# A change to a kernel

A Trainium2 kernel in raw Bass. Each change is traced through the code before it is run; then its result is given, and at the end why.

## The inputs

From the reference program:

~~~python
D_MODEL = 1024
BATCH = 1
SEQ = 128
DEPTH = 2
DEC_BATCH = 1
DEC_SEQ = 128
PAST_LEN = 128
GRID_W = 64
N_HEADS = 8
KV_HEADS = 2
GROUP = N_HEADS // KV_HEADS
HEAD_DIM = 64
ATTN_WIDTH = N_HEADS * HEAD_DIM
KV_WIDTH = KV_HEADS * HEAD_DIM
Q_BLOCK = 128
ROPE_THETA = 10000.0
GLA_HEADS = 4
GLA_DK = 64
GLA_DV = 128
GLA_KW = GLA_HEADS * GLA_DK
GLA_VW = GLA_HEADS * GLA_DV
GLA_RANK = 16
GLA_GATE_NORM = 16.0
GLA_CHUNK = 16
N_EXPERTS = 16
N_GROUPS = 4
EXPERTS_PER_GROUP = N_EXPERTS // N_GROUPS
TOP_K = 2
D_EXPERT = 512
NORM_EPS = 1e-6
IN_SPLIT_WIDTHS = (ATTN_WIDTH, KV_WIDTH, KV_WIDTH, GLA_KW, GLA_KW, GLA_VW, GLA_VW, GLA_RANK, GLA_RANK, D_MODEL, D_MODEL)
IN_WIDTH = ATTN_WIDTH + 2 * KV_WIDTH + 2 * GLA_KW + 2 * GLA_VW + 2 * GLA_RANK + 2 * D_MODEL
kernel_name = 'hybrid_diffusion_gqa_gla_groupmoe_step'
_drawn_inputs = setup_inputs
def setup_inputs(seed: int = 0) -> dict:
    key = jax.random.key(seed)
    ks = jax.random.split(key, 26)
    f32 = jnp.float32
    nrm = lambda k, shape, s=1.0: jax.random.normal(k, shape, f32) * s
    return {
        'x_prompt': nrm(ks[0], (BATCH, SEQ, D_MODEL)),
        'x_sample': nrm(ks[1], (DEC_BATCH, DEC_SEQ, D_MODEL)),
        'cache_k': nrm(ks[2], (DEC_BATCH, DEPTH, PAST_LEN, KV_HEADS, HEAD_DIM)),
        'cache_v': nrm(ks[3], (DEC_BATCH, DEPTH, PAST_LEN, KV_HEADS, HEAD_DIM)),
        'state_gla': nrm(ks[4], (DEC_BATCH, DEPTH, 2, GLA_HEADS, GLA_DK, GLA_DV)),
        'c': nrm(ks[5], (DEC_BATCH, D_MODEL)),
        'c_ctx': nrm(ks[6], (D_MODEL,)),
        'norm1': 1.0 + nrm(ks[7], (DEPTH, D_MODEL), 0.02),
        'norm2': 1.0 + nrm(ks[8], (DEPTH, D_MODEL), 0.02),
        'w_ada': nrm(ks[9], (DEPTH, D_MODEL, 6 * D_MODEL), 0.5 * D_MODEL ** -0.5),
        'b_ada': nrm(ks[10], (DEPTH, 6 * D_MODEL), 0.02),
        'w_in': nrm(ks[11], (DEPTH, D_MODEL, IN_WIDTH), D_MODEL ** -0.5),
        'q_norm': 1.0 + nrm(ks[12], (DEPTH, HEAD_DIM), 0.02),
        'k_norm': 1.0 + nrm(ks[13], (DEPTH, HEAD_DIM), 0.02),
        'gla_w2': nrm(ks[14], (DEPTH, 2, GLA_RANK, GLA_KW), GLA_RANK ** -0.5),
        'gla_b': nrm(ks[15], (DEPTH, 2, GLA_KW), 0.1),
        'gla_norm': 1.0 + nrm(ks[16], (DEPTH, GLA_DV), 0.02),
        'w_pa': nrm(ks[17], (DEPTH, ATTN_WIDTH, D_MODEL), ATTN_WIDTH ** -0.5),
        'w_pb': nrm(ks[18], (DEPTH, GLA_VW, D_MODEL), GLA_VW ** -0.5),
        'w_out': nrm(ks[19], (DEPTH, D_MODEL, D_MODEL), D_MODEL ** -0.5),
        'router_w': nrm(ks[20], (D_MODEL, N_EXPERTS), D_MODEL ** -0.5),
        'router_bias': nrm(ks[21], (N_EXPERTS,), 0.01),
        'w_gate': nrm(ks[22], (DEPTH, N_EXPERTS, D_MODEL, D_EXPERT), D_MODEL ** -0.5),
        'w_up': nrm(ks[23], (DEPTH, N_EXPERTS, D_MODEL, D_EXPERT), D_MODEL ** -0.5),
        'w_down': nrm(ks[24], (DEPTH, N_EXPERTS, D_EXPERT, D_MODEL), D_EXPERT ** -0.5),
    }
def setup_inputs(seed=0):
    import zlib
    import numpy as np
    out = dict(_drawn_inputs(seed))
    spreads = {}
    factors = {'q_norm': 7.451, 'k_norm': 2.742, 'cache_k': 8.0, 'cache_v': 8.0}
    for name, (base, spread) in spreads.items():
        noise = np.random.default_rng([zlib.crc32(name.encode()), seed]).standard_normal(out[name].shape)
        drawn = base * np.exp(spread * noise) if base else spread * noise
        out[name] = __import__('jax').numpy.asarray(drawn.astype(out[name].dtype))
    for name, factor in factors.items():
        out[name] = (out[name] * factor).astype(out[name].dtype)
    return out
~~~

## The kernel

This version passes the check below. Parts that the changes do not touch are left out, as marked.

~~~python
from contextlib import ExitStack
import numpy as np
import concourse.bass as bass
from concourse import mybir
F32 = mybir.dt.float32
I32 = mybir.dt.int32
ALU = mybir.AluOpType
ACT = mybir.ActivationFunctionType
AX = mybir.AxisListType.X
P = 128
T = 128
S = 2
NT = S * T
LAYERS = 2
D = 1024
KT = D // P
HD = 64
HEADS = 8
KVH = 2
G = HEADS // KVH
ROPE_THETA = 10000.0
GRID_W = 64
GH = 4
DK = 64
DV = 128
RANK = 16
NE = 16
NG = 4
EPG = NE // NG
FE = 512
FT = FE // P
EPS = 1e-6
NEG = -3.0e38
Q0, K0, V0, GQ0, GK0, GV0, GG0, LR0, GA0, GB0 = 0, 512, 640, 768, 1024, 1280, 1792, 2304, 2336, 3360
IN_W = 4384
EXP_LN = "natural_log_exp_and_others"
RSQ = 5
SQUARES = 2 + KT
TMW = LR0
IN_UNITS = [(0, 512), (512, 512), (1024, 512), (1536, 512), (2048, 288)]
GATE_UNITS = [(GA0, 512), (GA0 + 512, 512), (GB0, 512), (GB0 + 512, 512)]
RING = 6
UNIT = 4096
ADA = 12
SLOTS = 64
PAIRS = NE // 2
MORE_PAIR = 4
MORE = (0, 1, 2)
LEVELS = 7
LV_COLS = LEVELS * T
KE_DVE = 2
D_W = LV_COLS + 2 * T
CONSTS = [("ident", P), ("ones", P), ("before", P), ("slot", SLOTS), ("cos", HD), ("sin", HD), ("order_g", NG),
          ("order_e", NE), ("dec_f", D_W), ("dec_b", D_W), ("mask", LV_COLS + T)]
PARAMS = [("cond", KT * S), ("b_ada", LAYERS * 48), ("norm1", LAYERS * KT), ("norm2", LAYERS * KT),
          ("bias_r", NE), ("w_r", KT * 32)]
LPARAMS = [("state", GH * DV), ("ck", P), ("cv", P), ("w2", 2 * GH * DK), ("qn", HD), ("kn", HD), ("gln", DV)]
def offsets(parts):
    at, out = 0, {}
    for name, n in parts:
        out[name] = (at, n)
        at += n
    return out, at
CO, CW = offsets(CONSTS)
C_LATE = CO["dec_f"][0]
PO, PW = offsets(PARAMS)
LO, LW = offsets(LPARAMS)
HOLE = ("none", 0)
def fill_list(l):
    gates = [("gate", c) for c in range(8)]
    ada = [("ada", a) for a in range(ADA)]
    pa = [("pa", m) for m in range(4)]
    if l + 1 < LAYERS:
        return gates + [ada[4], HOLE, pa[0], HOLE, pa[1], HOLE, ada[5], HOLE, pa[2], HOLE, pa[3], ada[6], ada[7], ada[8],
                        ada[9], ada[10], ada[11]]
    return gates + [HOLE, HOLE, ada[6], HOLE, pa[0], HOLE, pa[1], HOLE, pa[2], HOLE, pa[3], HOLE, ada[7], HOLE, ada[8],
                    ada[9]]
def early_units(l):
    return [4, 5] if l else []
def window(l):
    return [(l + 1, a) for a in range(4)] if l + 1 < LAYERS else [(l, ADA - 2), (l, ADA - 1)]
def ada_before_experts(l):
    return ADA * (l + 1) if l + 1 < LAYERS else ADA * (l + 1) - 2
EARLY = 1
def dense_order():
    out = [(0, "ada", a) for a in range(4)]
    for l in range(LAYERS):
        out += [(l, "ada", a) for a in early_units(l)]
        out += [(l, "in", n) for n in range(len(IN_UNITS))]
        for kind, n in fill_list(l):
            if kind == "ada" or (kind, n) == ("pa", 0):
                out.append((l, kind, n))
            elif kind == "gate" and n % 2 == 0:
                out.append((l, "gates", n // 2))
        out += [(l, "pb", 0), (l, "out", 0), (l, "out", 1)]
        out += [(ll, "ada", a) for ll, a in window(l)]
    return out
ORDER = dense_order()
PLACE = {key: n for n, key in enumerate(ORDER)}
BEFORE = [PLACE[(w[0], "ada", w[1])] + 1 for w in (window(l)[-1] for l in range(LAYERS))]
def build(nc, xT, consts, params, lparams, w_ada, w_in, w_pa, w_pb, w_out, w_gate, w_up, w_down,
          yT, new_k, new_v, new_state):
    ctx = ExitStack()
    with ctx:
        def sb(name, shape, dt=F32):
            return ctx.enter_context(nc.sbuf_tensor(name, shape, dt))
        def sem(name):
            return ctx.enter_context(nc.semaphore(name))
# ... lines 109 to 129 left out
        ps = ctx.enter_context(nc.psum_tensor("ps", [P, 8, 512], F32))
# ... lines 131 to 140 left out
        def C(name):
            at, n = CO[name]
            return cst[:, at:at + n]
        def PR(name):
            at, n = PO[name]
            return par[:, at:at + n]
        def LP(name):
            at, n = LO[name]
            return lpar[:, at:at + n]
        ident, ones = C("ident"), C("ones")
        BIG_RMS = (rs[:, :], qk2[:, 0, :, :].rearrange("p a t -> p (a t)"), qk2[:, 1, :, :].rearrange("p a t -> p (a t)"))
        QK_RMS = (sm[:, 32:52], sm[:, 64:84], sm[:, 84:104])
        GLA_RMS = (sm[:, 52:56], sm[:, 104:108], sm[:, 108:112])
# ... lines 154 to 157 left out
        tmf = tm[:, :, :].rearrange("p s n -> p (s n)")
        hg = tmf[:, 0:1024].rearrange("p (k n) -> p k n", k=KT)
        yy = tmf[:, 1024:2048]
        eg = tmf[:, 2048:2560].rearrange("p (a n) -> p a n", a=2)
        aa = tmf[:, 2560:3072].rearrange("p (a n) -> p a n", a=2)
        at_ = tmf[:, 3072:3584].rearrange("p (a n) -> p a n", a=FT)
# ... lines 164 to 174 left out
        moe_full = [[sem(f"moe_full{l}_{u}") for u in range(RING)] for l in range(LAYERS)]
        more_full = [[sem(f"more_full{l}_{u}") for u in MORE] for l in range(LAYERS)]
        cond_exp, cs_ready, zeroed = sem("cond_exp"), sem("cs_ready"), sem("zeroed")
        ada_rows, ada_copied, ada_cols, ada_mod = sem("ada_rows"), sem("ada_copied"), sem("ada_cols"), sem("ada_mod")
        sq_act, sq_dve, ssum, xr_ready = sem("sq_act"), sem("sq_dve"), sem("ssum"), sem("xr_ready")
        gain_ready = sem("gain_ready")
        var_ready, rsq_ready = sem("var_ready"), sem("rsq_ready")
        h_dve, h_act = sem("h_dve"), sem("h_act")
        proj, proj_copied, proj_lr, lr_copied = sem("proj"), sem("proj_copied"), sem("proj_lr"), sem("lr_copied")
        la_mm, la_min, la_ln, la_ready = sem("la_mm"), sem("la_min"), sem("la_ln"), sem("la_ready")
        gg_exp, gg_ready = sem("gg_exp"), sem("gg_ready")
        k_normed, qk_ready = sem("k_normed"), sem("qk_ready")
        att_t, att_copied = sem("att_t"), sem("att_copied")
        scored, maxed, exped, normed = sem("scored"), sem("maxed"), sem("exped"), sem("normed")
        prob_t, prob_copied, att_o, att_o_copied = sem("prob_t"), sem("prob_copied"), sem("att_o"), sem("att_o_copied")
        gate_mm, gate_exp, gate_sig = sem("gate_mm"), sem("gate_exp"), sem("gate_sig")
        g_t, g_copied, g_dec, g_exp = sem("g_t"), sem("g_copied"), sem("g_dec"), sem("g_exp")
        g_qe, g_ke, g_lev, g_st, g_o, g_o_copied = (sem("g_qe"), sem("g_ke"), sem("g_lev"), sem("g_st"), sem("g_o"),
                                                    sem("g_o_copied"))
        g_kt, g_kt_copied, g_sf_copied = sem("g_kt"), sem("g_kt_copied"), sem("g_sf_copied")
        g_normed, g_nt, g_nt_copied = sem("g_normed"), sem("g_nt"), sem("g_nt_copied")
        pa_mm, pa_used, pb_mm, merged = sem("pa_mm"), sem("pa_used"), sem("pb_mm"), sem("merged")
        out_mm, x_mid, x_done = sem("out_mm"), sem("x_mid"), sem("x_done")
        r_rows, r_copied, r_sum = sem("r_rows"), sem("r_copied"), sem("r_sum")
        r_log, r_exp_in, h2_t, h2_copied = sem("r_log"), sem("r_exp_in"), sem("h2_t"), sem("h2_copied")
        sel_ready, pos_mm, routed = sem("sel_ready"), sem("pos_mm"), sem("routed")
        def per_layer(name):
            return [sem(f"{name}{l}") for l in range(LAYERS)]
        m_onehot, m_gather, m_hg = per_layer("m_onehot"), per_layer("m_gather"), per_layer("m_hg")
        m_gwt, m_gwt_copied, m_sig = per_layer("m_gwt"), per_layer("m_gwt_copied"), per_layer("m_sig")
        m_gu = [[sem(f"m_gu{l}_{half}") for half in range(2)] for l in range(LAYERS)]
        m_dn = [[sem(f"m_dn{l}_{half}") for half in range(2)] for l in range(LAYERS)]
        m_act, m_at, m_at_copied = per_layer("m_act"), per_layer("m_at"), per_layer("m_at_copied")
        m_dy, m_y, m_scat, m_x = per_layer("m_dy"), per_layer("m_y"), per_layer("m_scat"), per_layer("m_x")
        kv_out, st_out, y_out = sem("kv_out"), sem("st_out"), sem("y_out")
        dve_step, act_step, pool_step = sem("dve_step"), sem("act_step"), sem("pool_step")
        def unit_src(key):
            _, kind, n = key
            l = key[0]
            rows = lambda w: w.rearrange("(k p) n -> p k n", p=P)
            if kind == "ada":
                return rows(w_ada[l])[:, :, n * 512:(n + 1) * 512]
            if kind in ("in", "gates"):
                at, w = (IN_UNITS if kind == "in" else GATE_UNITS)[n]
                return rows(w_in[l])[:, :, at:at + w]
            if kind == "out":
                return rows(w_out[l])[:, :, n * 512:(n + 1) * 512]
            return rows({"pa": w_pa, "pb": w_pb}[kind][l])
        def unit(key):
            n = PLACE[key]
            kts = 4 if key[1] in ("pa", "pb") else KT
            w = IN_UNITS[key[2]][1] if key[1] == "in" else UNIT // kts
            return ring[:, n % RING, 0:kts * w].rearrange("p (k n) -> p k n", k=kts), n
        def expert_space(l, u, in_more):
            if in_more and u in MORE:
                return (more[:, 0, :], more[:, 1, :], mixer[:, NT:NT + UNIT])[u]
            return ring[:, (BEFORE[l] + u) % RING, :]
        def gu_unit(l, half, e, in_more):
            return expert_space(l, 2 * half + e, in_more).rearrange("p (j k n) -> p j k n", j=2, k=KT)
        def down_unit(l, half):
            return expert_space(l, 4 + half, False).rearrange("p (e k n) -> p e k n", e=2, k=FT // 2)
        def used(n):
            l, kind, i = ORDER[n]
            return {"ada": (ada_rows, ADA * l + i + 1),
                    "in": (proj, 10 * l + 2 * i + 2),
                    "gates": (gate_mm, 8 * l + 2 * i + 2),
                    "pa": (pa_mm, 4 * l + 4), "pb": (pb_mm, 4 * l + 4), "out": (out_mm, KT * l + 4 * i + 4)}[kind]
        block = ctx.enter_context(nc.Block())
        @block.sync
        def _(sp):
            sp.dma_start(par[:, :], params).then_inc(in_p, 16)
            sp.dma_start(x[:, :, :], xT).then_inc(in_x, 16)
            sp.dma_start(cst[:, 0:C_LATE], consts[:, 0:C_LATE]).then_inc(in_c, 16)
            def expert_unit(l, pr, u, full, in_more=False):
                for j in range(2):
                    if u < 4:
                        hh, e = u // 2, u % 2
                        src = (w_gate, w_up)[j][l, bass.ds(pr * 2 + e, 1)].rearrange("o (k p) n -> p (o k) n", p=P)
                        src, dst = src[:, :, hh * 256:(hh + 1) * 256], gu_unit(l, hh, e, in_more)[:, j]
                    else:
                        src = w_down[l, bass.ds(pr * 2 + j, 1)].rearrange("o (k p) n -> p (o k) n", p=P)
                        src, dst = src[:, 2 * (u - 4):2 * (u - 4) + 2, :], down_unit(l, u - 4)[:, j]
                    sp.dma_start(dst, src).then_inc(full, 16)
            def pair(l, pr, waits, first=0):
                for u in range(first, RING):
                    sp.wait_ge(*waits[u])
                    expert_unit(l, pr, u, moe_full[l][u])
            def more_unit(l, u):
                expert_unit(l, MORE_PAIR, u, more_full[l][u], True)
            def expert_use(l, q):
                return [(m_gu[l][0], q + 1)] * 2 + [(m_gu[l][1], q + 1)] * 2 + [(m_dn[l][0], q + 1), (m_dn[l][1], q + 1)]
            def pass_end(l, q):
                m = len(MORE)
                pair(l, MORE_PAIR, expert_use(l, q + MORE_PAIR), m)
                pair(l, MORE_PAIR + 1, expert_use(l, q + MORE_PAIR)[:m] + expert_use(l, q + MORE_PAIR + 1)[m:])
                with sp.Fori(MORE_PAIR + 2, PAIRS) as pr:
                    pair(l, pr, expert_use(l, q + pr))
            n = 0
            for l in range(LAYERS):
                while n < BEFORE[l]:
                    dst, _ = unit(ORDER[n])
                    if n >= RING:
                        sp.wait_ge(*used(n - RING))
                    if l and n - BEFORE[l - 1] < RING:
                        sp.wait_ge(*expert_use(l - 1, passes * PAIRS)[n - BEFORE[l - 1]])
                    sp.dma_start(dst, unit_src(ORDER[n])).then_inc(dense_full[n % RING], 16)
                    n += 1
                    if n == RING:
                        sp.dma_start(cst[:, C_LATE:CW], consts[:, C_LATE:CW]).then_inc(in_d, 16)
                sp.wait_ge(merged, 4 * (l + 1))
                more_unit(l, 0)
                more_unit(l, 2)
                pair(l, 0, [used(n - RING + u) for u in range(RING)])
                sp.wait_ge(h2_t, 4 * (l + 1))
                more_unit(l, 1)
                with sp.Fori(1, MORE_PAIR) as pr:
                    pair(l, pr, expert_use(l, pr))
                pass_end(l, 0)
                sp.wait_ge(routed, l + 1)
                passes = sp.snap(sp.value_load(npass[0:1, l:l + 1], min_val=1, max_val=4))
                with sp.If(passes - 1):
                    with sp.Fori(1, passes) as pss:
                        sp.wait_ge(m_gu[l][1], pss * PAIRS)
                        for u in MORE:
                            more_unit(l, u)
                        with sp.Fori(0, MORE_PAIR) as pr:
                            pair(l, pr, expert_use(l, pss * PAIRS + pr))
                        pass_end(l, pss * PAIRS)
            sp.wait_ge(m_x[LAYERS - 1], passes * (4 * PAIRS))
            sp.dma_start(yT[:, 0:6, :], x[:, 0:6, :]).then_inc(y_out, 16)
# ... lines 305 to 308 left out
        def _(pe):
            def full(*key):
                w, n = unit(key)
                pe.wait_ge(dense_full[n % RING], 16 * (n // RING + 1))
                return w
            def ada_a(l, a):
                w = full(l, "ada", a)
                if l or a:
                    pe.wait_ge(ada_copied, l * ADA + a)
                for k in range(KT):
                    j = 32 * (k % 4)
                    mm = pe.matmul(ps[j:j + 32, 7, :], cs[:, k, :], w[:, k, :], start=k < 4, stop=k >= 4)
                mm.then_inc(ada_rows, 1)
            def ada_b(l, a):
                pe.wait_ge(ada_copied, l * ADA + a + 1)
                if l or a:
                    pe.wait_ge(ada_mod, l * ADA + a)
                for i in range(4):
                    mm = pe.transpose(ps[:, 6, i * P:(i + 1) * P], adarow[:, i * P:(i + 1) * P], ident)
                mm.then_inc(ada_cols, 1)
            def gate_chunk(l, c):
                w = full(l, "gates", c // 2)
                if l or c:
                    pe.wait_ge(gate_exp, l * 8 + c)
                for i in range(2):
                    m = (c % 2) * 2 + i
                    for k in range(KT):
                        mm = pe.matmul(ps[:, 5, i * NT:(i + 1) * NT], w[:, k, m * P:(m + 1) * P], h[:, k, :],
                                       start=k == 0, stop=k == KT - 1)
                mm.then_inc(gate_mm, 1)
# ... lines 339 to 351 left out
            def flush():
                while late:
                    ada_b(*late.pop())
            def fill(l):
                flush()
                if fills:
                    kind, n = fills.pop(0)
                    if kind == "ada":
                        ada_a(l, n)
                        late.append((l, n))
                    elif kind == "gate":
                        gate_chunk(l, n)
                    elif kind == "pa":
                        pa_chunk(l, n)
            def norm_sum(k0, k1):
                for k in range(k0, k1):
                    mm = pe.matmul(ps[:, 0, 0:NT], ones, h[:, k, :], start=k == 0, stop=k == KT - 1)
                if k1 == KT:
                    mm.then_inc(ssum, 1)
            def norm_sum_mid(l, k):
                pe.wait_ge(sq_act, SQUARES * l + 3 + k)
                norm_sum(k, k + 1)
# ... lines 374 to 376 left out
            for l in range(LAYERS):
# ... lines 378 to 469 left out
                def gla_in(i):
                    s, hh = i // GH, i % GH
                    n = 8 * l + i
                    if i:
# ... lines 474 to 476 left out
                    for j, at in enumerate((GQ0, GK0)):
                        for d in range(2):
                            mm = pe.matmul(ps[d * DK:(d + 1) * DK, 4, j * T:(j + 1) * T],
                                           tm[:, s, at + hh * DK:at + (hh + 1) * DK], ident, start=True, stop=True)
                    mm.then_inc(g_t, 1)
                    if i:
                        pe.wait_ge(g_exp, n)
                    last = ((512, 512, 0),) if s == 0 else ((512, 384, 0), (LV_COLS + T, T, 384))
                    for half, parts in enumerate((((0, 512, 0),), last)):
                        for at, w, to in parts:
                            for d, dec in enumerate((C("dec_f"), C("dec_b"))):
                                mm = pe.matmul(ps[d * DK:(d + 1) * DK, half, to:to + w],
                                               la[:, s, d * GH * DK + hh * DK:d * GH * DK + (hh + 1) * DK],
                                               dec[:, at:at + w], start=True, stop=True)
                    mm.then_inc(g_dec, 1)
# ... lines 492 to 503 left out
                def gla_keys(i):
                    pe.wait_ge(g_copied, 8 * l + i + 2)
                    pe.transpose(ps[:, 4, 384:512], kst[:, :], ident).then_inc(g_kt, 1)
                def gla_out(i):
                    s, hh = i // GH, i % GH
                    n = 8 * l + i
                    pe.wait_ge(g_st, n + 1)
# ... lines 511 to 513 left out
                    if s == 0:
                        pe.wait_ge(g_kt_copied, 4 * l + i + 1)
                    val = tm[:, s, GV0 + hh * DV:GV0 + (hh + 1) * DV]
                    mm = pe.matmul(ps[:, 4, 256:384], st[:, :], val, start=True, stop=s == 0)
                    if s:
                        mm = pe.matmul(ps[:, 4, 256:384], qin[:, :], LP("state")[:, hh * DV:(hh + 1) * DV],
                                       start=False, stop=True)
                    else:
# ... lines 522 to 553 left out
                for b in range(KT):
# ... lines 555 to 557 left out
                    for k in range(KT):
                        if b == 0 and k % 2 == 0:
                            pe.wait_ge(merged, 4 * l + k // 2 + 1)
                        mm = pe.matmul(ps[:, 4 + b % 4, (b // 4) * NT:(b // 4 + 1) * NT], w[:, k, (b % 4) * P:(b % 4 + 1) * P],
# ... lines 562 to 577 left out
                mm.then_inc(r_rows, 1)
                for b in range(4):
                    for j in range(4):
                        s, k = (4 * b + j) // KT, (4 * b + j) % KT
                        mm = pe.transpose(ps[:, 2 + b, j * P:(j + 1) * P], h[:, k, s * T:(s + 1) * T], ident)
                    mm.then_inc(h2_t, 1)
                    if b == 0:
                        pe.wait_ge(r_copied, l + 1)
                        for s in range(S):
                            mm = pe.transpose(ps[:, 1, NT + s * T:NT + (s + 1) * T], rrow[:, s * T:(s + 1) * T], ident)
                        mm.then_inc(r_log, 1)
                ada_b(*win[1])
                for w in win[2:3]:
                    ada_a(*w)
                pe.wait_ge(sel_ready, l + 1)
                sel = rt[:, 0, :, :]
                for s in range(S):
                    if s:
                        pe.matmul(ps[:, 1, 64 + NE:64 + 2 * NE], ones, sel[:, 0, :], start=True, stop=False)
                    pe.matmul(ps[:, 1, 64 + s * NE:64 + (s + 1) * NE], C("before"), sel[:, s, :], start=s == 0, stop=True)
                for s in range(S):
                    mm = pe.matmul(ps[:, 1, 128:128 + NE], ones, sel[:, s, :], start=s == 0, stop=s == 1)
                mm.then_inc(pos_mm, 1)
                if win[2:]:
                    ada_b(*win[2])
                    ada_a(*win[3])
                    ada_b(*win[3])
                pe.wait_ge(h2_copied, 4 * (l + 1))
                pe.wait_ge(routed, l + 1)
                passes = pe.snap(pe.value_load(npass[0:1, l:l + 1], min_val=1, max_val=4))
                for s_ in (m_gather[l], m_gwt[l], *m_gu[l], m_at[l], *m_dn[l], m_scat[l]):
                    pe.sem_inc(s_, 1)
                pe.wait_ge(ada_mod, ada_before_experts(l) + len(win))
                def gather(pss, pr, b):
                    if b == 0:
                        pe.wait_ge(m_onehot[l], pss * PAIRS + pr + 2)
                    for j in range(4):
                        for s in range(S):
                            k = 4 * b + j
                            mm = pe.matmul(ps[:, 4 + b, j * P:(j + 1) * P], h2tok[:, s, k * P:(k + 1) * P], gg[:, s, :],
                                           start=s == 0, stop=s == 1)
                    mm.then_inc(m_gather[l], 1)
                def turn_gates(q):
                    pe.wait_ge(m_gwt_copied[l], q + 1)
                    for s in range(S):
                        mm = pe.transpose(ps[:, 7, s * P:(s + 1) * P], gw[:, s, :], ident)
                    mm.then_inc(m_gwt[l], 1)
                def expert_pair(pss, pr, in_more=False, later=False, last=False):
                    q = pss * PAIRS + pr
                    for half in range(2):
                        pe.wait_ge(m_act[l], q * 2 + 1)
                        for e in range(2):
                            u = 2 * half + e
                            if u not in MORE:
                                pe.wait_ge(moe_full[l][u], q * 32 + 32)
                            elif in_more:
                                pe.wait_ge(more_full[l][u], pss * 32 + 32)
                            else:
                                loads = pr if later else pr + 1
                                pe.wait_ge(moe_full[l][u], pss * (32 * (PAIRS - 1)) + loads * 32)
                        for k in range(KT):
                            if half == 0 and k in (0, 4):
                                pe.wait_ge(m_hg[l], q * 2 + 2 + k // 4)
                            for e in range(2):
                                r = e * SLOTS
                                mm = pe.matmul(ps[r:r + SLOTS, half, :].rearrange("p (j n) -> p j n", j=2), hg[:, k, r:r + SLOTS],
                                               gu_unit(l, half, e, in_more)[:, :, k, :], start=k == 0, stop=k == KT - 1)
                        mm.then_inc(m_gu[l][half], 1)
                    pe.wait_ge(m_x[l], q * 4 + 1)
                    pe.wait_ge(m_y[l], q * 2 + 1)
                    def down(k, n):
                        for e in range(2):
                            r = e * SLOTS
                            mm = pe.matmul(ps[r:r + SLOTS, 2 + n, :], at_[:, k, r:r + SLOTS],
                                           down_unit(l, k // 2)[:, e, k % 2, n * 512:(n + 1) * 512],
                                           start=k == 0, stop=k == FT - 1)
                        return mm
                    for half in range(2):
                        pe.wait_ge(m_act[l], q * 2 + 2 + half)
                        pe.wait_ge(m_at_copied[l], q * 2 + 1 + half)
                        for j in range(2):
                            mm = pe.transpose(ps[:, 6, (2 * half + j) * P:(2 * half + j + 1) * P],
                                              aa[:, half, j * P:(j + 1) * P], ident)
                        mm.then_inc(m_at[l], 1)
                        if not last:
                            gather(pss, pr + 1, half)
                        pe.wait_ge(m_at_copied[l], q * 2 + 2 + half)
                        pe.wait_ge(moe_full[l][4 + half], q * 32 + 32)
                        if half == 0:
                            for k in range(2):
                                for n in range(2):
                                    mm = down(k, n)
                            mm.then_inc(m_dn[l][0], 1)
                        else:
                            for n in range(2):
                                down(2, n)
                                down(3, n).then_inc((m_dy[l], m_dn[l][1])[n], 1)
                    if not last:
                        turn_gates(q + 1)
                        pe.wait_ge(m_hg[l], q * 2 + 5)
                    pe.wait_ge(m_gwt_copied[l], q + 2)
                    for f in range(4):
                        if f % 2 == 0:
                            pe.wait_ge(m_y[l], q * 2 + 2 + f // 2)
                        if f >= 2:
                            pe.wait_ge(m_x[l], q * 4 + f)
                        for j in range(2):
                            k = 2 * f + j
                            mm = pe.matmul(ps[:, 4 + f % 2, j * NT:(j + 1) * NT], yy[:, k * P:(k + 1) * P], gwt,
                                           start=True, stop=True)
                        mm.then_inc(m_scat[l], 1)
                with pe.Fori(0, passes) as pss:
                    pe.wait_ge(m_x[l], pss * (PAIRS * 4) + 1)
                    for b in range(2):
                        gather(pss, 0, b)
                    turn_gates(pss * PAIRS)
                    with pe.Fori(0, MORE_PAIR) as pr:
                        expert_pair(pss, pr)
                    expert_pair(pss, MORE_PAIR, in_more=True)
                    with pe.Fori(MORE_PAIR + 1, PAIRS - 1) as pr:
                        expert_pair(pss, pr, later=True)
                    expert_pair(pss, PAIRS - 1, later=True, last=True)
        @block.scalar
        def _(act):
            steps = [0]
            def link(ins):
                steps[0] += 1
                ins.then_inc(act_step, 1)
                act.wait_ge(act_step, steps[0])
            def copy(out, in_, scale=1.0):
                return act.activation(out, in_, ACT.Copy, scale=scale)
            def inv_root(work, step):
                act.wait_ge(var_ready, step)
                link(act.activation(work[1], work[0], ACT.Ln))
                act.activation(work[1], work[1], ACT.Exp, scale=-0.5).then_inc(rsq_ready, 1)
            def squares(k0, k1):
                act.activation(h[:, k0:k1, :], x[:, k0:k1, :], ACT.Square).then_inc(sq_act, 1)
            def modulate(l, n):
                act.wait_ge(gain_ready, 2 * l + n + 1)
                for k in range(4, KT):
                    if k % 2 == 0:
                        act.wait_ge(xr_ready, 4 * (2 * l + n) + k - 3)
                    for s in range(S):
                        c = slice(s * T, (s + 1) * T)
                        ins = act.activation(h[:, k, c], h[:, k, c], ACT.Identity, bias=mod[:, l, 24 * n + k, s:s + 1],
                                             scale=modA[:, n, k, s:s + 1])
                    ins.then_inc(h_act, 1)
            def ada_copy(l, a):
                act.wait_ge(ada_rows, l * ADA + a + 1)
                if l or a:
                    act.wait_ge(ada_cols, l * ADA + a)
                copy(adarow[:, :], ps[:, 7, :]).then_inc(ada_copied, 1)
            def gate_copy(l, c):
                act.wait_ge(gate_mm, 8 * l + c + 1)
                if c == 0:
                    act.wait_ge(la_ready, 2 * l + 2)
                if c == 4:
                    act.wait_ge(gg_ready, l + 1)
                to = (sga if c < 4 else sgb)[:, 2 * (c % 4):2 * (c % 4) + 2, :]
                copy(to, ps[:, 5, :].rearrange("p (a n) -> p a n", a=2)).then_inc(gate_exp, 1)
            def gate_sigmoids(l):
                act.wait_ge(gate_exp, 8 * (l + 1))
                act.activation(sga[:, :, :], sga[:, :, :], ACT.Sigmoid)
                act.activation(sgb[:, :, :], sgb[:, :, :], ACT.Sigmoid).then_inc(gate_sig, 1)
                act.preload_act_table_set(EXP_LN)
            fills = []
            def fill(l):
                if fills:
                    kind, n = fills.pop(0)
                    if kind == "ada":
                        ada_copy(l, n)
                    elif kind == "gate":
                        gate_copy(l, n)
                    elif kind == "pa" and n == 0:
                        gate_sigmoids(l)
            act.preload_act_table_set(EXP_LN)
# ... lines 754 to 756 left out
            for l in range(LAYERS):
# ... lines 758 to 779 left out
                act.activation(sgb[:, 0:4, :].rearrange("p (s a) n -> p s (a n)", s=S), tm[:, :, GG0:LR0],
                               ACT.Sigmoid).then_inc(gg_exp, 1)
                act.preload_act_table_set(EXP_LN)
                for s in range(S):
# ... lines 784 to 832 left out
                def gla_kt(i):
                    if i < GH:
                        m = 4 * l + i
                        act.wait_ge(g_kt, m + 1)
                        if i:
                            act.wait_ge(g_o, 8 * l + i)
                        copy(lrt[:, 0:T], ps[:, 4, 384:512]).then_inc(g_kt_copied, 1)
                def gla_out(i):
                    s, hh = i // GH, i % GH
                    n = 8 * l + i
                    act.wait_ge(g_o, n + 1)
                    if s == 0:
                        if l and i == 0:
                            act.wait_ge(st_out, 16 * l)
                        copy(sfin[:, hh, :], ps[:, 4, 384:512]).then_inc(g_sf_copied, 1)
                    copy(tm[:, s, hh * DV:(hh + 1) * DV], ps[:, 4, 256:384]).then_inc(g_o_copied, 1)
                act.wait_ge(prob_t, 4 * (l + 1))
                act.wait_ge(att_o, 4 * (l + 1))
# ... lines 851 to 870 left out
                    squares(k, k + 1)
                inv_root(BIG_RMS, RSQ * l + 5)
                for w in window(l)[:2]:
                    ada_copy(*w)
                modulate(l, 1)
                act.wait_ge(r_rows, l + 1)
                copy(rrow, ps[:, 1, 0:NT]).then_inc(r_copied, 1)
                act.wait_ge(r_sum, l + 1)
                act.activation(rt[:, 1, :, :], rt[:, 1, :, :], ACT.Exp, scale=-1.0).then_inc(r_exp_in, 1)
                for b in range(4):
                    act.wait_ge(h2_t, 4 * l + b + 1)
                    copy(sgb[:, 2 * b:2 * b + 2, :], ps[:, 2 + b, :].rearrange("p (a n) -> p a n", a=2)).then_inc(h2_copied, 1)
                for w in window(l)[2:]:
                    ada_copy(*w)
                act.wait_ge(kv_out, 32 * (l + 1))
                act.wait_ge(routed, l + 1)
                passes = act.snap(act.value_load(npass[0:1, l:l + 1], min_val=1, max_val=4))
                for s_ in (m_hg, m_gwt_copied, m_sig, m_at_copied, m_y):
                    act.sem_inc(s_[l], 1)
                act.preload_act_table(ACT.Sigmoid)
                def gathered(q, b):
                    act.wait_ge(m_gather[l], q * 2 + 2 + b)
                    if b == 0:
                        act.wait_ge(m_gu[l][1], q + 1)
                    copy(hg[:, 4 * b:4 * b + 4, :], ps[:, 4 + b, :].rearrange("p (a n) -> p a n", a=4)).then_inc(m_hg[l], 1)
                def turned_gates(q):
                    act.wait_ge(m_gwt[l], q + 2)
                    act.wait_ge(m_scat[l], q * 4 + 1)
                    copy(gwt, ps[:, 7, 0:NT]).then_inc(m_gwt_copied[l], 1)
                def expert_pair(q, last):
                    for half in range(2):
                        act.wait_ge(m_gu[l][half], q + 2)
                        act.wait_ge(m_act[l], q * 2 + 1)
                        act.activation(eg[:, half, :], ps[:, half, 0:256], ACT.Sigmoid).then_inc(m_sig[l], 1)
                    for half in range(2):
                        act.wait_ge(m_at[l], q * 2 + 2 + half)
                        act.wait_ge(m_dn[l][half], q + 1)
                        copy(at_[:, 2 * half:2 * half + 2, :],
                             ps[:, 6, half * 256:(half + 1) * 256].rearrange("p (a n) -> p a n", a=2)
                             ).then_inc(m_at_copied[l], 1)
                        if not last:
                            gathered(q + 1, half)
                    for n in range(2):
                        act.wait_ge(*((m_dy[l], q + 1), (m_dn[l][1], q + 2))[n])
                        copy(yy[:, n * 512:(n + 1) * 512], ps[:, 2 + n, :]).then_inc(m_y[l], 1)
                    if not last:
                        turned_gates(q + 1)
                with act.Fori(0, passes) as pss:
                    for b in range(2):
                        gathered(pss * PAIRS, b)
                    turned_gates(pss * PAIRS)
                    with act.Fori(0, PAIRS - 1) as pr:
                        expert_pair(pss * PAIRS + pr, False)
                    expert_pair(pss * PAIRS + (PAIRS - 1), True)
        @block.vector
        def _(dve):
            steps = [0]
            def link(ins):
                steps[0] += 1
                ins.then_inc(dve_step, 1)
                dve.wait_ge(dve_step, steps[0])
            def rows(ap, shape):
                return ap.unsqueeze(1).to_broadcast(shape)
            def each(ap, shape):
                return ap.unsqueeze(len(shape) - 1).to_broadcast(shape)
            def inv_rms(work, n, src, step):
                v, y, t = work
                dve.tensor_scalar(v, src, 1.0 / n, EPS, ALU.mult, ALU.add).then_inc(var_ready, 1)
                dve.wait_ge(rsq_ready, step)
                link(dve.tensor_tensor(t, y, y, ALU.mult))
                link(dve.scalar_tensor_tensor(t, t, -0.5, v, ALU.mult, ALU.mult))
                link(dve.scalar_tensor_tensor(v, t, 1.5, y, ALU.add, ALU.mult))
            def one_over_one_plus(ap):
                link(dve.tensor_scalar(ap, ap, 1.0, None, ALU.add))
                link(dve.reciprocal(ap, ap))
            def squares():
                dve.tensor_tensor(h[:, 6:KT, :], x[:, 6:KT, :], x[:, 6:KT, :], ALU.mult).then_inc(sq_dve, 1)
            def gains(l, n):
                dve.wait_ge(ada_mod, l * ADA + (4 if n == 0 else 10))
                norm = PR("norm1" if n == 0 else "norm2")[:, l * KT:(l + 1) * KT]
                c = mod[:, l, 24 * n + 8:24 * n + 16, :]
                link(dve.tensor_scalar(modA[:, n, :, :], c, 1.0, None, ALU.add))
                dve.tensor_tensor(modA[:, n, :, :], modA[:, n, :, :], each(norm, [P, KT, S]),
                                  ALU.mult).then_inc(gain_ready, 1)
                dve.wait_ge(gain_ready, 2 * l + n + 1)
            def norm_sum(l, n):
                if l or n:
                    gains(l, n)
                dve.wait_ge(ssum, 2 * l + n + 1)
                inv_rms(BIG_RMS, D, ps[:, 0, 0:NT], RSQ * l + (1 if n == 0 else 5))
                for k in (4, 0, 6, 2):
                    dve.tensor_tensor(h[:, k:k + 2, :], x[:, k:k + 2, :], rows(rs[:, :], [P, 2, NT]),
                                      ALU.mult).then_inc(xr_ready, 1)
            def norm_mod(l, n):
                if not (l or n):
                    gains(l, n)
                dve.wait_ge(xr_ready, 4 * (2 * l + n + 1))
                for k in range(4):
                    for s in range(S):
                        c = slice(s * T, (s + 1) * T)
                        ins = dve.tensor_scalar(h[:, k, c], h[:, k, c], modA[:, n, k, s:s + 1],
                                                mod[:, l, 24 * n + k, s:s + 1], ALU.mult, ALU.add)
                    ins.then_inc(h_dve, 1)
            def ada_bias(l, a):
                dve.wait_ge(ada_cols, l * ADA + a + 1)
                b = PR("b_ada")[:, l * 48 + 4 * a:l * 48 + 4 * a + 4]
                m = mod[:, l, 4 * a:4 * a + 4, :]
                parts = ps[:, 6, :].rearrange("p (a q n) -> p a n q", a=4, q=4)[:, :, 0:S, :]
                link(dve.tensor_reduce(m, parts, AX, ALU.add))
                dve.tensor_tensor(m, m, each(b, [P, 4, S]), ALU.add).then_inc(ada_mod, 1)
            def merge_a(l, m):
                dve.wait_ge(gate_sig, l + 1)
                dve.wait_ge(pa_mm, 4 * l + m + 1)
                a = sga[:, 2 * m:2 * m + 2, :]
                dve.tensor_tensor(a, a, ps[:, 5, :].rearrange("p (a n) -> p a n", a=2), ALU.mult).then_inc(pa_used, 1)
            fills, late = [], []
            def fill(l):
                while late:
                    ada_bias(*late.pop())
                if fills:
                    kind, n = fills.pop(0)
                    if kind == "ada":
                        late.append((l, n))
                    elif kind == "pa":
                        merge_a(l, n)
# ... lines 996 to 1003 left out
            for l in range(LAYERS):
# ... lines 1005 to 1139 left out
                for k in range(KT):
                    dve.wait_ge(out_mm, KT * l + k + 1)
                    for s in range(S):
                        c, at = slice(s * T, (s + 1) * T), (k // 4) * NT + s * T
                        ins = dve.scalar_tensor_tensor(x[:, k, c], ps[:, 4 + k % 4, at:at + T], mod[:, l, 16 + k, s:s + 1],
                                                       x[:, k, c], ALU.mult, ALU.add)
# ... lines 1146 to 1163 left out
                def first_max(vals, flags, n, order):
                    link(dve.tensor_reduce(sm[:, 8:10], vals, AX, ALU.max))
                    link(dve.tensor_tensor(flags, vals, each(sm[:, 8:10], [P, S, n]), ALU.is_equal))
                    link(dve.tensor_tensor(flags, flags, rows(order, [P, S, n]), ALU.mult))
                    link(dve.tensor_reduce(sm[:, 8:10], flags, AX, ALU.max))
                    link(dve.tensor_tensor(flags, flags, each(sm[:, 8:10], [P, S, n]), ALU.is_equal))
# ... lines 1170 to 1183 left out
                for j in range(3):
                    ins = dve.tensor_scalar(sm[:, 9 + j:10 + j], sm[:, 8:9], float(SLOTS * (j + 1)), None, ALU.is_gt)
                link(ins)
                link(dve.tensor_reduce(sm[:, 12:13], sm[:, 9:12], AX, ALU.add))
# ... lines 1188 to 1190 left out
                                              sel, ALU.add, ALU.mult))
                link(dve.tensor_tensor(gates, score, sel, ALU.mult))
                link(dve.tensor_reduce(sm[:, 8:10], gates, AX, ALU.add))
                link(dve.reciprocal(sm[:, 8:10], sm[:, 8:10]))
                link(dve.tensor_tensor(gates, gates, each(sm[:, 8:10], [P, S, NE]), ALU.mult))
                for w in window(l)[2:]:
                    ada_bias(*w)
                dve.wait_ge(ada_mod, ada_before_experts(l) + len(window(l)))
                for s_ in (m_onehot, m_act, m_x):
                    dve.sem_inc(s_[l], 1)
                def onehots(pr, gathered):
                    if gathered is not None:
                        dve.wait_ge(m_gather[l], gathered * 2 + 1)
                        dve.wait_ge(m_gwt[l], gathered + 1)
                    for s in range(S):
                        for e in range(2):
                            at = posm[:, s, bass.ds(pr * 2 + e, 1)]
                            c = slice(e * SLOTS, (e + 1) * SLOTS)
                            dve.tensor_scalar(gg[:, s, c], C("slot"), at, None, ALU.is_equal)
                            ins = dve.tensor_scalar(gw[:, s, c], C("slot"), at, gates[:, s, bass.ds(pr * 2 + e, 1)],
                                                    ALU.is_equal, ALU.mult)
                    ins.then_inc(m_onehot[l], 1)
                dve.wait_ge(kv_out, 32 * (l + 1))
                onehots(0, None)
                dve.wait_ge(routed, l + 1)
                passes = dve.snap(dve.value_load(npass[0:1, l:l + 1], min_val=1, max_val=4))
                def activate(q):
                    for half in range(2):
                        dve.wait_ge(m_sig[l], q * 2 + 2 + half)
                        dve.wait_ge(m_at[l], q * 2 + 1)
                        gate, up, e = ps[:, half, 0:256], ps[:, half, 256:512], eg[:, half, :]
                        dve.tensor_tensor(e, e, gate, ALU.mult).then_inc(m_silu[l], 1)
                        dve.wait_ge(m_silu[l], q * 2 + 1 + half)
                        dve.tensor_tensor(aa[:, half, :], e, up, ALU.mult).then_inc(m_act[l], 1)
                def add_experts(q):
                    for f in range(4):
                        dve.wait_ge(m_scat[l], q * 4 + f + 2)
                        for j in range(2):
                            for s in range(S):
                                k, c = 2 * f + j, slice(s * T, (s + 1) * T)
                                ins = dve.scalar_tensor_tensor(
                                    x[:, k, c], ps[:, 4 + f % 2, j * NT + s * T:j * NT + (s + 1) * T],
                                    mod[:, l, 40 + k, s:s + 1], x[:, k, c], ALU.mult, ALU.add)
                        ins.then_inc(m_x[l], 1)
                with dve.Fori(0, passes) as pss:
                    with dve.Fori(0, PAIRS - 1) as pr:
                        q = pss * PAIRS + pr
                        onehots(pr + 1, q + 1)
                        activate(q)
                        add_experts(q)
                    dve.tensor_scalar(posm, posm, -float(SLOTS), None, ALU.add).then_inc(m_shift[l], 1)
                    dve.wait_ge(m_shift[l], pss + 1)
                    onehots(0, pss * PAIRS + PAIRS)
                    activate(pss * PAIRS + (PAIRS - 1))
                    add_experts(pss * PAIRS + (PAIRS - 1))
                dve.wait_ge(m_x[l], passes * (4 * PAIRS) + 1)
                dve.memset(sm[:, 0:1], 0.0).then_inc(x_done, 1)
        @block.gpsimd
        def _(pool):
            for l in range(LAYERS):
                if l:
# ... lines 1252 to 1280 left out
def side(eng, out, decay, vals, level, keys):
    half = P >> (level + 1)
    for d in range(2):
        r = slice(d * DK, (d + 1) * DK)
        right = (d + keys + 1) % 2
        def part(ap):
            v = ap.rearrange("p (b c n) -> p b c n", c=2, n=half)
            return v[:, :, right, :]
        ins = eng.tensor_tensor(part(out[r, level, :]), part(vals[r, :]), part(decay[r, level * T:(level + 1) * T]),
                                ALU.mult)
    return ins
def shape_constants():
    c = np.zeros((P, CW), np.float32)
    def put(name, v):
        at, n = CO[name]
        c[:, at:at + n] = v
# ... lines 1297 to 1302 left out
        half = P >> (v + 1)
# ... lines 1304 to 1311 left out
    put("before", u < t)
    put("slot", np.arange(1, SLOTS + 1)[None])
    inv = (np.float32(ROPE_THETA) ** (-np.arange(0, HD // 2, 2, dtype=np.float32) / np.float32(HD // 2))).astype(np.float32)
    row = (np.arange(T) // int(GRID_W)).astype(np.float32)[:, None] * inv
# ... lines 1316 to 1321 left out
def kernel(**inputs):
# ... lines 1323 to 1325 left out
    L = LAYERS
    def chan(v):
        v = v.reshape(v.shape[:-1] + (v.shape[-1] // P, P))
        return np.moveaxis(v, -1, 0)
# ... lines 1330 to 1341 left out
        def put(name, v, rows=P):
            at, n = LO[name]
            lparams[l, 0:rows, at:at + n] = v
# ... lines 1345 to 1361 left out
    args = [nc.dram_tensor(n, v.shape, F32, kind="ExternalInput").ap() for n, v in arrays.items()]
    args += [nc.dram_tensor(n, s, F32, kind="ExternalOutput").ap() for n, s in outs]
# ... lines 1364 to 1370 left out
~~~

## The check

Each version is built for the chip and then run in the instruction-level simulator with its race detector on. The run must end, and the outputs must be finite and agree with the reference within bounds. A version can fail by a data race, a semaphore race, a deadlock, NaN or inf, wrong values, a read of memory that it has not written, or a refusal by the build. The simulator fills memory that was never written with NaN and refuses most reads of bytes that still belong to an earlier tile. The race detector takes semaphore waits and drains, with what follows from them, as order. Queue order serves between TensorE's matmuls and transposes, except in the row-tile case below; on another engine it does not order a compute instruction's write after an earlier compute instruction's read, whatever the distance. It also counts as data races, when nothing orders them, two engines on one PSUM bank and 32-partition quadrant, reads included; two matmuls from different row tiles of one tiling mode into one bank and quadrant; and two Pool instructions in which different Q7 cores both read or both write the same 16 partitions, the cores being counted from each operand's start partition. A wait on an engine's compute instruction covers its earlier compute instructions. Most reads of SBUF or PSUM bytes last written under another tensor's name are refused, padding included.

## Change 1, to the kernel above

~~~diff
--- before.py
+++ after.py
@@ -14,6 +14,7 @@
 LAYERS = 2
 D = 1024
 KT = D // P
+KH = KT // 2
 HD = 64
 HEADS = 8
 KVH = 2
@@ -202,6 +203,7 @@
             return [sem(f"{name}{l}") for l in range(LAYERS)]
         m_onehot, m_gather, m_hg = per_layer("m_onehot"), per_layer("m_gather"), per_layer("m_hg")
         m_gwt, m_gwt_copied, m_sig = per_layer("m_gwt"), per_layer("m_gwt_copied"), per_layer("m_sig")
+        m_rows = per_layer("m_rows")
         m_gu = [[sem(f"m_gu{l}_{half}") for half in range(2)] for l in range(LAYERS)]
         m_dn = [[sem(f"m_dn{l}_{half}") for half in range(2)] for l in range(LAYERS)]
         m_act, m_at, m_at_copied = per_layer("m_act"), per_layer("m_at"), per_layer("m_at_copied")
@@ -229,8 +231,8 @@
             if in_more and u in MORE:
                 return (more[:, 0, :], more[:, 1, :], mixer[:, NT:NT + UNIT])[u]
             return ring[:, (BEFORE[l] + u) % RING, :]
-        def gu_unit(l, half, e, in_more):
-            return expert_space(l, 2 * half + e, in_more).rearrange("p (j k n) -> p j k n", j=2, k=KT)
+        def gu_unit(l, kh, e, in_more):
+            return expert_space(l, 2 * kh + e, in_more).rearrange("p (j k n) -> p j k n", j=2, k=KH)
         def down_unit(l, half):
             return expert_space(l, 4 + half, False).rearrange("p (e k n) -> p e k n", e=2, k=FT // 2)
         def used(n):
@@ -248,9 +250,9 @@
             def expert_unit(l, pr, u, full, in_more=False):
                 for j in range(2):
                     if u < 4:
-                        hh, e = u // 2, u % 2
+                        kh, e = u // 2, u % 2
                         src = (w_gate, w_up)[j][l, bass.ds(pr * 2 + e, 1)].rearrange("o (k p) n -> p (o k) n", p=P)
-                        src, dst = src[:, :, hh * 256:(hh + 1) * 256], gu_unit(l, hh, e, in_more)[:, j]
+                        src, dst = src[:, kh * KH:(kh + 1) * KH, :], gu_unit(l, kh, e, in_more)[:, j]
                     else:
                         src = w_down[l, bass.ds(pr * 2 + j, 1)].rearrange("o (k p) n -> p (o k) n", p=P)
                         src, dst = src[:, 2 * (u - 4):2 * (u - 4) + 2, :], down_unit(l, u - 4)[:, j]
@@ -262,7 +264,7 @@
             def more_unit(l, u):
                 expert_unit(l, MORE_PAIR, u, more_full[l][u], True)
             def expert_use(l, q):
-                return [(m_gu[l][0], q + 1)] * 2 + [(m_gu[l][1], q + 1)] * 2 + [(m_dn[l][0], q + 1), (m_dn[l][1], q + 1)]
+                return [(m_rows[l], q + 1)] * 2 + [(m_gu[l][1], q + 1)] * 2 + [(m_dn[l][0], q + 1), (m_dn[l][1], q + 1)]
             def pass_end(l, q):
                 m = len(MORE)
                 pair(l, MORE_PAIR, expert_use(l, q + MORE_PAIR), m)
@@ -605,7 +607,7 @@
                 pe.wait_ge(h2_copied, 4 * (l + 1))
                 pe.wait_ge(routed, l + 1)
                 passes = pe.snap(pe.value_load(npass[0:1, l:l + 1], min_val=1, max_val=4))
-                for s_ in (m_gather[l], m_gwt[l], *m_gu[l], m_at[l], *m_dn[l], m_scat[l]):
+                for s_ in (m_gather[l], m_gwt[l], m_rows[l], *m_gu[l], m_at[l], *m_dn[l], m_scat[l]):
                     pe.sem_inc(s_, 1)
                 pe.wait_ge(ada_mod, ada_before_experts(l) + len(win))
                 def gather(pss, pr, b):
@@ -624,10 +626,10 @@
                     mm.then_inc(m_gwt[l], 1)
                 def expert_pair(pss, pr, in_more=False, later=False, last=False):
                     q = pss * PAIRS + pr
-                    for half in range(2):
-                        pe.wait_ge(m_act[l], q * 2 + 1)
+                    pe.wait_ge(m_act[l], q * 2 + 1)
+                    for kh in range(2):
                         for e in range(2):
-                            u = 2 * half + e
+                            u = 2 * kh + e
                             if u not in MORE:
                                 pe.wait_ge(moe_full[l][u], q * 32 + 32)
                             elif in_more:
@@ -635,14 +637,20 @@
                             else:
                                 loads = pr if later else pr + 1
                                 pe.wait_ge(moe_full[l][u], pss * (32 * (PAIRS - 1)) + loads * 32)
-                        for k in range(KT):
-                            if half == 0 and k in (0, 4):
-                                pe.wait_ge(m_hg[l], q * 2 + 2 + k // 4)
-                            for e in range(2):
-                                r = e * SLOTS
-                                mm = pe.matmul(ps[r:r + SLOTS, half, :].rearrange("p (j n) -> p j n", j=2), hg[:, k, r:r + SLOTS],
-                                               gu_unit(l, half, e, in_more)[:, :, k, :], start=k == 0, stop=k == KT - 1)
-                        mm.then_inc(m_gu[l][half], 1)
+                        pe.wait_ge(m_hg[l], q * 2 + 2 + kh)
+                        for half in range(2):
+                            for kk in range(KH):
+                                k = kh * KH + kk
+                                for e in range(2):
+                                    r = e * SLOTS
+                                    mm = pe.matmul(ps[r:r + SLOTS, half, :].rearrange("p (j n) -> p j n", j=2),
+                                                   hg[:, k, r:r + SLOTS],
+                                                   gu_unit(l, kh, e, in_more)[:, :, kk, half * 256:(half + 1) * 256],
+                                                   start=k == 0, stop=k == KT - 1)
+                            if kh:
+                                mm.then_inc(m_gu[l][half], 1)
+                        if kh == 0:
+                            mm.then_inc(m_rows[l], 1)
                     pe.wait_ge(m_x[l], q * 4 + 1)
                     pe.wait_ge(m_y[l], q * 2 + 1)
                     def down(k, n):
~~~

### Trace

1. The diff, hunk by hunk:
   - `KH = KT // 2` = 4, a Python constant.
   - `m_rows` is a new semaphore per layer.
   - `gu_unit(l, kh, e, ...)` picks slot `2 * kh + e` and views its 4096 floats as j=2, k=4, n=512. It was k=8, n=256.
   - `expert_unit` loads rows `kh*KH:(kh+1)*KH` at all 512 columns. It loaded all rows at 256 columns.
   - `expert_use` has units 0 and 1 wait on `m_rows` where they waited on `m_gu[l][0]`.
   - The PE preset list gains `m_rows[l]`.
   - In `expert_pair` the `m_act` wait is issued once. The loops become kh, half, kk, e, over PSUM banks 0 and 1, `hg` and units 0 to 3. `m_rows` rises after kh=0, and `m_gu` rises per half during kh=1.

2. Sizes and shapes of the load. The view holds 2*4*512 = 4096 = `UNIT`, so it fills `ring[:, slot, :]`, `more[:, 0/1, :]` and `mixer[:, NT:NT+UNIT]` exactly, as 2*8*256 did. The source is `[P, 8, 512]`, since FE = 512. Sliced at kh=1 it is rows 4:8, `[P, 4, 512]`. The destination `gu_unit(...)[:, j]` is also `[P, 4, 512]`. Both innermost runs are contiguous, 2 KiB per row tile. The partitions come from dim 0 on the SBUF side. Load shapes agree.

3. Do the matmuls read the matching weights? For kh=1, kk=2, k is 6. The load put source row tile 4+2 = 6 at index 2 of unit 2+e. The stationary operand is `hg[:, 6, r:r+64]`. The moving operand `[:, :, kk, half*256:(half+1)*256]` has shape `[P, 2, 256]`: gate columns of that half, then up columns. The output `ps[r:r+64, half, :]` viewed as j=2, n=256 puts gate at 0:256 and up at 256:512. ScalarE reads `ps[:, half, 0:256]` as gate, and DVE takes 256:512 as up. For k=0, kh=0, kk=0 and for k=7, kh=1, kk=3 the same mapping holds. Each of the 8 row tiles is used once per half, in ascending k, so the sums are the former ones.

4. Two groups are now open at once, bank 0 and bank 1. Could one start clear the other's bits? `start=k == 0` fires at kh=0, half=0 on bank 0 and at kh=0, half=1 on bank 1. The Trainium skill's PSUM page limits the cleared region to the one 2 KiB bank and the quadrants written. Bank 1's start therefore leaves bank 0's bits set, and k=4 adds to them. Within one bank, e=0 writes partitions 0 to 63 and e=1 writes 64 to 127, disjoint quadrants, each with its own start. All operands span 128 contraction rows, so no second row tile exists. Output width is 512 fp32, one bank. This closes.

5. The single `m_act` wait. `m_act` starts at 1 through the DVE `sem_inc` and gains 2 per pair. `wait_ge(m_act, q*2+1)` at q=3 asks for 7 = 1 + 6, both halves of pairs 0 to 2. Each DVE `activate` follows `m_sig`, so the ScalarE reads of banks 0 and 1 are also covered. Bank 1 is now written earlier than before, but that threshold already covered both banks. For the first trip, bank 1 held routing results. The `routed` wait and the `m_onehot` wait in `gather` come ahead; DVE issues `onehots` after computing `gates`, whose linked steps follow its reads of the positions. This closes too.

6. When ScalarE reads bank 0, may PE still write it? `m_gu[0]` now rises after kh=1, half=0, k=7, e=1. The remaining matmuls, kh=1 half=1, write bank 1 only. ScalarE waits `m_gu[l][0] >= q+2`: at q=0 that is 2, preset 1 plus one. For half 1 it waits `m_gu[l][1] >= 2`, after the last bank-1 matmul. DVE reads bank 0 after `m_sig`. Different banks do not collide.

7. `hg` availability. `m_hg` has preset 1 and gains 2 per pair. kh=0 waits `q*2+2`, covering tiles 0:4; kh=1 waits `q*2+3`, covering tiles 4:8. At q=7 these are 16 and 17, as the old `k // 4` form gave. kh=0, half=1 rereads tiles 0:4, still present: the overwrite in `gathered(q+1, 0)` needs `m_gu[l][1] >= q+2`, which rises after every `hg` read of pair q.

8. Are units 0 and 1 overwritten too early? All their reads lie in kh=0, both halves. `m_rows` is attached outside the half loop, to the half=1, kk=3, e=1 matmul. Counts: preset 1, plus one per pair. SP loading pair 1 waits `m_rows >= 2`, so pair 0's kh=0 is complete; pair 3 waits 4. Units 2 and 3 wait `m_gu[l][1]`, which rises after kh=1 half=1, their last reader. Attaching to `m_gu[0]` would have missed the half=1 reads of units 2 and 3, but no load uses it.

9. The spare units. Pair 4 reads `more` for u = 0, 1, 2 and the ring for u=3. `gu_unit(l, 1, 1, True)` gives slot 3, not in `MORE`, hence the ring, and PE waits `moe_full[l][3]` for it. In `pass_end`, pair 5's units 0 and 1 wait `m_rows >= q+5`, preset plus pairs 0 to 3, whose pair 3 is the last ring reader. Unit 2 waits `m_gu[1] >= q+5`, likewise. PE expects `loads = pr` = 5 at pair 5: pairs 0 to 3 plus 5, so 160. In a second pass `more_unit` waits `m_gu[1] >= 8`, preset plus pairs 0 to 6, which includes pair 4. The addresses of slots are as before.

10. Layer turnover. For l=1 the first six dense loads past `BEFORE[0]` wait `expert_use(0, passes * PAIRS)`. With passes=1, units 0 and 1 need `m_rows[0] >= 9` = 1 + 8, exactly the final value. It is reachable and covers pair 7.

11. Could a wait be met by the wrong increment? All `m_rows` increments come from PE, one preset then one per pair in completion order; the TensorE page says matmuls complete in program order. SP is the only waiter, and its smallest threshold is 2. For `moe_full[l][0]`, pair q+1's load is issued after `m_rows` for pair q, which follows PE's wait for pair q's load; likewise units 2 and 3 through `m_gu[1]`. No two loads share a count in flight ahead of a pending wait.

12. Deadlock. Pair q, kh=0 needs units 0 and 1, issued first by SP with waits on pair q-1's kh=0, or pair 3's for pair 5. kh=1 needs units 2 and 3, waiting on pair q-1's end of gate/up. In the first pass pair 0's loads wait on the last dense units instead, and pair 4's spare loads on `merged` and `h2_t`, or in a later pass on `m_gu[l][1] >= pss * PAIRS`. Down units are issued afterwards as before. No edge points forward. The printed semaphore list stands below the 256 on the core, of which some are reserved, so two more likely fit.

13. Left-out lines of `gla_out`, `pa_chunk` and the others touch none of the renamed views as printed. The riskiest new access is SP overwriting units 0 and 1 while PE is still on the same pair's kh=1. It is closed by `mm.then_inc(m_rows[l], 1)` placed after both halves. No fault was found; the forecast is that the version passes.

Verdict before the run: it passes the check (chance of passing: 95 in 100).

### Result

The version passed the check. It also gave the right result on a Trainium2 chip.

## Why change 1 passed

A near version failed with a data race:

~~~text
PsumBankConflict: PSUM bank conflict (core 0): DVE READ(ps) and the earlier Activation READ(ps) both use PSUM bank 0, partitions 0-31, and nothing orders them: the earlier instruction is Activation instruction #159 and engine DVE is only synchronized with Activation instructions through #158.
Prior Instruction I-4410 : ACT Activation out=[dt.float32@tm_set+2304:[[4608, 128], [1, 256]]] in=[dt.float32@ps_set+256:[[4096, 128], [1, 256]], 0, 1, 0] func=ActivationFunctionType.Sigmoid  update:S[m_sig0]++1
[cut]
~~~

From that version to this one (the hunks that bear on the fault; 9 others are left out):

~~~diff
--- before.py
+++ after.py
@@ -637,13 +638,18 @@
                                 loads = pr if later else pr + 1
                                 pe.wait_ge(moe_full[l][u], pss * (32 * (PAIRS - 1)) + loads * 32)
-                        pe.wait_ge(m_hg[l], q * 2 + 2 + half)
-                        for kk in range(KH):
-                            k = half * KH + kk
-                            for j in range(2):
+                        pe.wait_ge(m_hg[l], q * 2 + 2 + kh)
+                        for half in range(2):
+                            for kk in range(KH):
+                                k = kh * KH + kk
                                 for e in range(2):
                                     r = e * SLOTS
-                                    mm = pe.matmul(ps[r:r + SLOTS, j, :], hg[:, k, r:r + SLOTS],
-                                                   gu_unit(l, half, e, in_more)[:, j, kk, :], start=k == 0, stop=k == KT - 1)
-                        mm.then_inc(m_gu[l][half], 1)
+                                    mm = pe.matmul(ps[r:r + SLOTS, half, :].rearrange("p (j n) -> p j n", j=2),
+                                                   hg[:, k, r:r + SLOTS],
+                                                   gu_unit(l, kh, e, in_more)[:, :, kk, half * 256:(half + 1) * 256],
+                                                   start=k == 0, stop=k == KT - 1)
+                            if kh:
+                                mm.then_inc(m_gu[l][half], 1)
+                        if kh == 0:
+                            mm.then_inc(m_rows[l], 1)
                     pe.wait_ge(m_x[l], q * 4 + 1)
                     pe.wait_ge(m_y[l], q * 2 + 1)
@@ -902,12 +907,9 @@
                     copy(gwt, ps[:, 7, 0:NT]).then_inc(m_gwt_copied[l], 1)
                 def expert_pair(q, last):
-                    act.wait_ge(m_gu[l][1], q + 2)
-                    act.wait_ge(m_act[l], q * 2 + 1)
                     for half in range(2):
-                        act.activation(eg[:, half, :], ps[:, 0, half * 256:(half + 1) * 256],
-                                       ACT.Sigmoid).then_inc(m_sig[l], 1)
+                        act.wait_ge(m_gu[l][half], q + 2)
+                        act.wait_ge(m_act[l], q * 2 + 1)
+                        act.activation(eg[:, half, :], ps[:, half, 0:256], ACT.Sigmoid).then_inc(m_sig[l], 1)
                     for half in range(2):
-                        if not last:
-                            gathered(q + 1, half)
                         act.wait_ge(m_at[l], q * 2 + 2 + half)
                         act.wait_ge(m_dn[l][half], q + 1)
@@ -1223,6 +1227,5 @@
                         dve.wait_ge(m_sig[l], q * 2 + 2 + half)
                         dve.wait_ge(m_at[l], q * 2 + 1)
-                        c = slice(half * 256, (half + 1) * 256)
-                        gate, up, e = ps[:, 0, c], ps[:, 1, c], eg[:, half, :]
+                        gate, up, e = ps[:, half, 0:256], ps[:, half, 256:512], eg[:, half, :]
                         dve.tensor_tensor(e, e, gate, ALU.mult).then_inc(m_silu[l], 1)
                         dve.wait_ge(m_silu[l], q * 2 + 1 + half)
~~~

The split by contraction rows could most easily have broken the bank layout. If each matmul took all 512 gate or up columns, gate would sit in bank 0 and up in bank 1. This version still writes `ps[r:r+SLOTS, half, :]` from columns `half * 256:(half + 1) * 256`, so one half's gate and up share one bank. ScalarE's second sigmoid then reads bank 1 while DVE, past `dve.wait_ge(m_sig[l], q * 2 + 2 + half)` for half 0, reads bank 0.

The near version wrote `ps[r:r + SLOTS, j, :]`, and both sigmoids read `ps[:, 0, ...]`. Its message shows a Sigmoid read at `ps_set+256`, the second half in bank 0, as Activation #159. DVE was ordered only through #158, likely the first sigmoid. The DVE read is likely the half 0 gate multiply. The rule, two engines on one bank and quadrant with reads included, comes from the check and the message; the Trainium skill's PSUM page measures it on trn2.

The other risk is reuse of units 0 and 1. `mm.then_inc(m_rows[l], 1)` follows both halves of `kh == 0`, so every read of them is complete. The PSUM page's one-bank clear lets both banks' groups stay open together.

The trace in hindsight. The forecast was right. Steps 4, 6 and 8 decide it: bank-local starts, one bank per half, and `m_rows` after the last read of units 0 and 1. Step 6 states the property that the near version lacked, though it does not test ScalarE's second sigmoid against DVE's first half by name.

Step 11 is false in "pair q+1's load is issued after `m_rows` for pair q": for pair 5, units 0 and 1 wait for `q + 5`, which is the preset plus pairs 0 to 3, so pair 3. PE has already waited for pair 3's load there, so the conclusion stands. Unit 2 of pair 5 likewise waits on `m_gu[l][1]` of pair 3, which makes "likewise units 2 and 3" in step 11 and "waiting on pair q-1's end of gate/up" in step 12 false for that load. Neither slip creates a forward edge. Step 9's "reads `more` for u = 0, 1, 2" is also loose: `expert_space` puts unit 2 in `mixer`, as step 2 has it.

Step 5 leans on left-out DVE lines for bank 1's routing reads, and step 12's semaphore total on a partly printed list. The passing run settles both for this build and simulator.

To carry over. When matmul loops are reordered by contraction rows, check which PSUM bank each reader engine uses per semaphore step, reads against reads included. Check also that the buffer's release follows its last read over all output halves.
